# A change to a kernel

A Trainium2 kernel in raw Bass. Each change is traced through the code before it is run; then its result is given, and at the end why.

## The inputs

From the reference program:

~~~python
D_MODEL = 1024
BATCH = 1
SEQ = 256
DEPTH = 1
CHUNK = 64
D_MIX = D_MODEL
N_GROUPS = 4
GROUP_W = D_MIX // N_GROUPS
HEAD_DIM = 64
FOX_HEADS = GROUP_W // HEAD_DIM
FOX_DH = HEAD_DIM
Q_BLOCK = 128
FOX_BIAS_INIT = 2.0
GDN_HEADS = GROUP_W // HEAD_DIM
GDN_DK = HEAD_DIM
GDN_DV = HEAD_DIM
GDN_CONV = 4
HG_HEADS = GROUP_W // HEAD_DIM
HG_DK = HEAD_DIM
HG_DV = HEAD_DIM
HG_KW = HG_HEADS * HG_DK
GLA_HEADS = GROUP_W // HEAD_DIM
GLA_DV = HEAD_DIM
GLA_DK = HEAD_DIM // 2
GLA_KW = GLA_HEADS * GLA_DK
GLA_RANK = 16
GLA_NORM = 16.0
LA_BLOCK = 16
D_FF = ((8 * D_MODEL // 3 + 255) // 256) * 256
FFN_CONV = 3
EPS = 1e-6
IN_SIZES = (
    3 * GROUP_W, FOX_HEADS,
    3 * GROUP_W, GDN_HEADS, GDN_HEADS, GROUP_W,
    HG_KW, HG_KW, GROUP_W, GROUP_W,
    2 * GLA_KW, GROUP_W, GLA_RANK, GROUP_W,
)
IN_COLS = sum(IN_SIZES)
A_HEADS = 8
A_HEAD_DIM = 64
A_WIDTH = A_HEADS * A_HEAD_DIM
MOBA_BLOCK = 256
MOBA_TOPK = 3
MOBA_Q_CHUNK = 32
B_HEADS = 8
B_NOPE = 64
B_ROPE = 32
def setup_inputs(seed=0):
    out = dict(first_inputs(seed))
    for name, value in second_inputs(seed + 1).items():
        if name != "x":
            out[name + "_2"] = value
    return out
def setup_inputs(seed=0):
    import zlib
    import numpy as np
    out = dict(_drawn_inputs(seed))
    spreads = {}
    factors = {'fox_b_f': 19.006,
     'gla_b_gk': 4.737,
     'ffn_conv_b': 4.253,
     'mix_norm_g_2': 8.0,
     'q_norm_g_2': 8.0,
     'kv_norm_g_2': 8.0,
     'ffn_norm_g_2': 43.766,
     'final_norm_g_2': 7.497}
    for name, (base, spread) in spreads.items():
        noise = np.random.default_rng([zlib.crc32(name.encode()), seed]).standard_normal(out[name].shape)
        drawn = base * np.exp(spread * noise) if base else spread * noise
        out[name] = jnp.asarray(drawn.astype(out[name].dtype))
    for name, factor in factors.items():
        out[name] = (out[name] * factor).astype(out[name].dtype)
    return out
~~~

## The kernel

This version passes the check below. Parts that the changes do not touch are left out, as marked.

~~~python
import math
import numpy as np
import concourse.bass as bass
from concourse import mybir
F32 = mybir.dt.float32
F16 = mybir.dt.float16
I32 = mybir.dt.int32
U32 = mybir.dt.uint32
ALU = mybir.AluOpType
ACT = mybir.ActivationFunctionType
AX = mybir.AxisListType
DEBUG = ()
S = 256
D = 1024
DFF = 2816
EPS = 1e-6
BIG = 1e30
TWO_PI = 2.0 * math.pi
PI_A = 6.28125
PI_B = 0.00193500518798828125
PI_C = TWO_PI - PI_A - PI_B
ROUND = 12582912.0
SLOT = 2048
NSLOTS = 5
AHEAD = 10
FIRST = 8
OPENINGS = [4, 7, 15]
SIDE_AT = 25600
RELAYED = (2, 4, 6, 8, 10, 12)
W_UP = 64.0
X_UP = 16.0
G_UP = 1024.0
FIRST_COLS = [
    ("gdn_b", 4), ("gdn_a", 4), ("fox_f", 4), ("gla_gk", 16), ("hg_f", 256),
    ("hg_q", 256), ("gla_q", 128), ("gla_k", 128),
    ("hg_i", 256), ("gla_v", 256),
    ("fox_q", 256), ("fox_k", 256),
    ("fox_v", 256), ("gdn_z", 256),
    ("hg_g", 256), ("gla_g", 256),
]
FIRST_AT = {}
_o = 0
for _n, _w in FIRST_COLS:
    FIRST_AT[_n] = _o
    _o += _w
NP1 = _o
FIRST_GROUPS = [284, 512, 512, 512, 512, 512]
SECOND_GROUPS = [512] * 7 + [416]
NP2 = 4000
CONST_AT = {}
def constant_block():
    p = np.arange(128)[:, None]
    f = np.arange(128)[None, :]
    parts = []
    def put(name, a):
        CONST_AT[name] = (sum(x.shape[1] for x in parts), a.shape[1])
        parts.append(np.ascontiguousarray(a, dtype=np.float32))
    put("ident", (p == f) * 1.0)
    put("tri", (p <= f) * 1.0)
    put("ones", np.ones((128, 128)))
    put("iota", np.tile(np.arange(128.0), (128, 1)))
    put("half", np.full((128, 16), -0.5))
    freq_a = np.float32(10000.0) ** (-np.arange(0, 64, 2, dtype=np.float32) / np.float32(64))
    freq_b = np.float32(10000.0) ** (-np.arange(0, 32, 2, dtype=np.float32) / np.float32(32))
    put("freq", np.tile(np.concatenate([freq_a, freq_b])[None, :], (128, 1)))
    causal = np.where(f <= p, 0.0, -BIG)
    put("causal", np.concatenate([causal, np.zeros((128, 128)), causal], 1))
    put("striu", (p > f) * 1.0)
    put("tri64", (p <= f) * (p // 64 == f // 64) * 1.0)
    put("bd64", (p // 64 == f // 64) * 1.0)
    put("gmask", np.where((p <= f) & (p // 64 == f // 64), 0.0, -BIG))
    put("hm64", (p // 64 == np.arange(2)[None, :]) * 1.0)
# ... lines 73 to 76 left out
        same = p // b == f // b
# ... lines 78 to 81 left out
        same = p // b == f // b
# ... lines 83 to 86 left out
CONSTS = constant_block()
NCONST = CONSTS.shape[1]
COLS = [("norm1", 8), ("norm2", 8), ("mix", 8), ("ffn", 8), ("qn", 2), ("kvn", 1), ("foxq", 1), ("foxk", 1),
        ("gconv", 24), ("fconv", 132), ("fbias", 44)]
COL_AT = {}
# ... lines 92 to 95 left out
NCOLS = _o
ROWS = [("foxo", 64), ("gdno", 64), ("hgo", 64), ("glao", 64), ("alog", 4), ("dtb", 4), ("foxb", 4), ("glab", 128)]
ROW_AT = {}
# ... lines 99 to 102 left out
NROWS = _o
def n_pieces(widths):
    return [(g, half, w) for g, w in enumerate(widths) for half in range(2)]
class Lane:
    def __init__(self, eng, sem):
        self.e = eng
        self.sem = sem
        self.n = 0
        self.past = {}
    def wait(self, *marks):
        for m in marks:
            if m is None:
                continue
            if type(m) is list:
                self.wait(*m)
                continue
            sem, value = m
            if self.past.get(id(sem), 0) < value:
                self.e.wait_ge(sem, value)
                self.past[id(sem)] = value
    def mark(self, ins):
        ins.then_inc(self.sem, 1)
        self.n += 1
        return (self.sem, self.n)
    def now(self):
        return (self.sem, self.n)
class Banks:
    def __init__(self, tensors, pe):
        self.free = [(t, None) for t in tensors]
        self.pe = pe
    def take(self):
        t, m = self.free.pop(0)
        self.pe.wait(m)
        return t
    def give(self, t, m):
        self.free.append((t, m))
class Ring:
    def __init__(self, lane, tensor, sems, loads, after):
        self.lane, self.tensor, self.sems, self.loads = lane, tensor, sems, loads
        self.issued = 0
        self.taken = 0
        self.held, self.released = [], {}
        self.lane.wait(after)
        for _ in range(NSLOTS):
            self.issue(None)
    def issue(self, mark):
        if self.issued >= len(self.loads):
            return
        k = self.issued % NSLOTS
        src = self.loads[self.issued]
        self.lane.wait(mark)
        n = src.shape[1]
        self.lane.e.dma_start(self.tensor[:, k * SLOT:k * SLOT + n], src).then_inc(self.sems[k], 16)
        self.issued += 1
    def take(self):
        i = self.taken
        self.taken += 1
        self.held.append(i)
        k = i % NSLOTS
        n = self.loads[i].shape[1]
        return self.tensor[:, k * SLOT:k * SLOT + n], (self.sems[k], 16 * (i // NSLOTS + 1))
    def give(self, mark, i=None):
        i = self.held[0] if i is None else i
        self.held.remove(i)
        self.released[i] = mark
        while self.issued - NSLOTS in self.released:
            self.issue(self.released.pop(self.issued - NSLOTS))
class Splits:
    def __init__(self, ring, A, V, bufs, count, first, free=None):
        self.ring, self.A, self.V, self.bufs = ring, A, V, bufs
        self.count, self.filled, self.taken = count, 0, 0
        self.marks = []
        for _ in range(first):
            self.fill(free)
    def fill(self, free):
# ... lines 178 to 189 left out
        self.ring.give(m, i)
        self.marks.append((hi[:, 0:n], lo[:, 0:n], m))
    def take(self):
        self.taken += 1
        return self.marks[self.taken - 1]
    def give(self, mark):
        self.fill(mark)
class Arena:
    def __init__(self, tensor, size):
        self.t, self.size, self.at = tensor, size, 0
    def take(self, *shape):
        n = int(np.prod(shape))
        assert self.at + n <= self.size, (self.at, n, self.size)
        ap = self.t[:, self.at:self.at + n]
        self.at += n
        if len(shape) == 2:
            return ap.rearrange("p (a b) -> p a b", a=shape[0])
        if len(shape) == 3:
            return ap.rearrange("p (a b c) -> p a b c", a=shape[0], b=shape[1])
        return ap
    def reset(self):
        self.at = 0
def bc(ap, *shape):
    return ap.broadcast_to([ap.shape[0], *shape])
def program(nc, d, out, dbg):
    tensors = {}
    def sbuf(name, n, dt=F32):
        return nc.alloc_sbuf_tensor(name, [128, n], dt)
    V = Lane(nc.vector, nc.alloc_semaphore("vector_done"))
    A = Lane(nc.scalar, nc.alloc_semaphore("scalar_done"))
    P = Lane(nc.tensor, nc.alloc_semaphore("tensor_done"))
    G = Lane(nc.gpsimd, nc.alloc_semaphore("gpsimd_done"))
    Y = Lane(nc.sync, nc.alloc_semaphore("sync_done"))
    banks = Banks([nc.alloc_psum_tensor(f"bank{i}", [128, 512], F32) for i in range(8)], P)
# ... lines 224 to 226 left out
    X = sbuf("X", 2 * D)[:, :].rearrange("p (t n) -> p t n", t=2)
    HT = sbuf("HT", 2 * D)[:, :].rearrange("p (c n) -> p c n", c=8)
# ... lines 229 to 231 left out
    ARENA = 33920
    arena = Arena(sbuf("arena", ARENA), ARENA)
    def K(name):
        a, n = CONST_AT[name]
        return cst[:, a:a + n]
    def C(name, i=0, n=1):
        a, _ = COL_AT[name]
        return cols[:, a + i:a + i + n]
    def R(name):
        a, n = ROW_AT[name]
        return rows[:, a:a + n]
    ident = K("ident")
    ones = K("ones")
    s_in = nc.alloc_semaphore("inputs_landed")
    s_x = nc.alloc_semaphore("x_landed")
    s_rest = nc.alloc_semaphore("rest_landed")
    s_x1 = nc.alloc_semaphore("second_tile_landed")
# ... lines 249 to 259 left out
    def list_loads(flat, sizes):
        at = 0
        for n in sizes:
            loads.append(flat[at:at + 128 * n].rearrange("(p n) -> p n", p=128))
            at += 128 * n
# ... lines 265 to 280 left out
    ring = Ring(Y, ring_t, [nc.alloc_semaphore(f"slot{i}_landed") for i in range(NSLOTS)], loads, x_marks)
# ... lines 282 to 284 left out
    def copy_out(dst, src, after, scale=None):
        turn[0] += 1
        if turn[0] % 2:
            A.wait(after)
            if scale is None:
                return A.mark(nc.scalar.copy(dst, src))
            return A.mark(nc.scalar.activation(dst, src, ACT.Copy, scale=scale))
        V.wait(after)
        if scale is None:
            return V.mark(nc.vector.tensor_copy(dst, src))
        return V.mark(nc.vector.tensor_scalar(dst, src, scale, None, ALU.mult))
    def v(ins):
        return V.mark(ins)
    def a(ins):
        return A.mark(ins)
    nv, na, nt, ng = nc.vector, nc.scalar, nc.tensor, nc.gpsimd
    def power_mhalf(ap, after):
        n = ap.shape[-1]
        G.wait(after)
        return G.mark(ng.tensor_tensor(ap, ap, K("half")[:, 0:n], ALU.pow))
    def barrier():
        marks = [lane.now() for lane in (V, A, P, G)]
        for lane in (V, A, P, G):
            lane.wait(*marks)
        return marks
    def norm_to_T(src, marks, gain, dst, xs, between=None):
        ss = tempo.take(4)
        got = []
        def square(t):
            for hf in range(2):
                A.wait(marks[t][hf])
                hs_ = slice(hf * 512, (hf + 1) * 512)
                m = a(na.activation(xs[:, t, hs_], src[:, t, hs_], ACT.Square,
                                    accum_out=ss[:, 2 * t + hf:2 * t + hf + 1]))
            return m
        def scaled(t, m):
            s_ = ss[:, 2 * t:2 * t + 1]
            V.wait(m)
            m = v(nv.tensor_tensor(s_, s_, ss[:, 2 * t + 1:2 * t + 2], ALU.add))
            V.wait(m)
            m = v(nv.tensor_scalar(s_, s_, 1.0 / D, EPS, ALU.mult, ALU.add))
            m = power_mhalf(s_, m)
            A.wait(m)
            V.wait(m, marks[t])
            return [a(na.activation(xs[:, t, 0:512], src[:, t, 0:512], ACT.Copy, scale=s_)),
                    v(nv.tensor_scalar(xs[:, t, 512:1024], src[:, t, 512:1024], s_, None, ALU.mult))]
        def turned(t, m):
            for q in range(2):
# ... lines 333 to 338 left out
                for i in range(4):
# ... lines 340 to 342 left out
                    if q == 0:
                        A.wait(pm)
                        cm = a(na.activation(o_ap, i_ap, ACT.Copy, scale=C(gain, c)))
                    else:
                        V.wait(pm)
                        cm = v(nv.tensor_scalar(o_ap, i_ap, C(gain, c), None, ALU.mult))
# ... lines 349 to 357 left out
    def split_buffers(at):
        return [tuple(arena.t[:, a_:a_ + 1024].bitcast(F16) for a_ in (at + 2048 * k, at + 2048 * k + 1024))
                for k in range(4)]
    def whole_at(at):
        return arena.t[:, at:at + 2 * D].rearrange("p (t n) -> p t n", t=2)
    def halves_at(at):
        return [arena.t[:, at + 1024 * k:at + 1024 * (k + 1)].bitcast(F16).rearrange("p (c n) -> p c n", c=8)
                for k in range(2)]
    def split_T(src, marks, hi, lo):
        chunks = src.shape[1]
        done = []
        for t in range(2):
            for c0 in range(0, chunks, 4):
                at = (slice(None), slice(c0, c0 + 4), slice(t * 128, (t + 1) * 128))
                A.wait(marks[2 * t + c0 // 4])
                m = a(na.activation(hi[at], src[at], ACT.Copy, scale=X_UP))
                V.wait(m, marks)
                done.append(v(nv.scalar_tensor_tensor(out=lo[at], in0=src[at], scalar=X_UP, in1=hi[at],
                                                      op0=ALU.mult, op1=ALU.subtract)))
        return done
    UN = 1.0 / (W_UP * X_UP)
    def three(out_, stat, mov, start, stop):
        nt.matmul(out_, stat[0], mov[0], start=start, stop=False)
        nt.matmul(out_, stat[0], mov[1], start=False, stop=False)
        return nt.matmul(out_, stat[1], mov[0], start=False, stop=stop)
    def project_n(hT, h_marks, widths, sink, chunks=8, per=4, splits=None, step=8):
        for g, w in enumerate(widths):
            pieces = []
            for c0 in range(0, chunks, per):
                if splits:
                    h_, l_, m = splits.take()
                    pieces.append(([x_.rearrange("p (c n) -> p c n", n=w) for x_ in (h_, l_)], m))
                else:
                    ap, m = ring.take()
                    pieces.append((ap.rearrange("p (c n) -> p c n", n=w), m))
            for t in range(2):
                b = banks.take()
                P.wait(h_marks)
                ts_ = slice(t * 128, (t + 1) * 128)
                for c in range(chunks):
                    ap, m = pieces[c // per]
# ... lines 399 to 429 left out
    def to_heads_T(srcs, after, dst, rows_n, scale=None):
        marks = []
# ... lines 432 to 443 left out
        return marks
    def head_rstd(src, n_heads, width, after, mean=True, scale=1.0, sq=None):
        if sq is None:
            sq = arena.take(2, n_heads * width)
# ... lines 448 to 460 left out
    def heads(ap, w=64):
        return ap.rearrange("p t (h w) -> p t h w", w=w)
    def over(sc, w=64):
        return sc.unsqueeze(3).broadcast_to([128, sc.shape[1], sc.shape[2], w])
    def out_norm(o, o_mark, gain, dst, gate=None, gate_mark=None):
# ... lines 466 to 478 left out
        return m
    def attention(n_heads, qT, kT, vN, scale, o, bias=None, ready=None):
        sums = tempo.take(2 * n_heads)
        mx = tempo.take(2 * n_heads)
# ... lines 483 to 488 left out
        for h in range(n_heads):
# ... lines 490 to 513 left out
            b = banks.take()
            P.wait(em)
            for i in range(3):
                tr = nt.transpose(b[:, i * 128:(i + 1) * 128], sc[k][:, i * 128:(i + 1) * 128], ident)
# ... lines 518 to 534 left out
            if j == 3:
                h0 = h - 3
                V.wait(em)
                m = v(nv.reciprocal(rec[:, 2 * h0:2 * h0 + 8], sums[:, 2 * h0:2 * h0 + 8]))
                V.wait(m, pm)
# ... lines 540 to 548 left out
    def by_turns(*gens):
        live = list(gens)
        while live:
            for g in list(live):
                try:
                    next(g)
                except StopIteration:
                    live.remove(g)
                yield
    def run(*gens):
        for _ in by_turns(*gens):
            pass
    def soft_terms(dst, x, after):
        V.wait(after)
        m = v(nv.scalar_tensor_tensor(out=dst, in0=x, scalar=-1.0, in1=x, op0=ALU.mult, op1=ALU.min))
        A.wait(m)
        m = a(na.activation(dst, dst, ACT.Exp))
        A.wait(m)
        return a(na.activation(dst, dst, ACT.Ln, bias=1.0))
    def log_sigmoid(dst, x, after):
        m = soft_terms(dst, x, after)
        V.wait(m)
        return v(nv.scalar_tensor_tensor(out=dst, in0=x, scalar=0.0, in1=dst, op0=ALU.min, op1=ALU.subtract))
# ... lines 572 to 579 left out
    MIX = HT.rearrange("p c n -> p (c n)").rearrange("p (t n) -> p t n", t=2)
    p1_marks = [None] * 6
    def cols_of(name):
        at = FIRST_AT[name]
        return P1[:, :, at:at + dict(FIRST_COLS)[name]]
    state = {}
    def gdn_conv():
        cm = []
        def sink(piece, b, pm):
            A.wait(pm)
            for k in range(2):
                i, at = 2 * piece + k, k * 256
                am = a(na.activation(conv[:, i, :], b[:, at:at + 256], ACT.Copy, scale=C("gconv", 4 * i + 3)))
            for k in range(2):
                i, at = 2 * piece + k, k * 256
                last = am
                for j in (1, 2, 3):
                    V.wait(pm, last)
# ... lines 598 to 617 left out
    def first_projection():
        def sink(g, t, b, pm, un):
            at = sum(FIRST_GROUPS[:g])
            w = FIRST_GROUPS[g]
            m = copy_out(P1[:, t, at:at + w], b[:, 0:w], pm)
            banks.give(b, m)
            p1_marks[g] = (p1_marks[g] or []) + [m]
        yield from project_n(HT, h_marks, FIRST_GROUPS, sink, step=4)
    first = first_projection()
    run(gdn_conv())
    for _ in range(4):
        next(first)
    def gdn():
# ... lines 631 to 661 left out
        pm = P.mark(mm)
# ... lines 663 to 676 left out
        a(na.activation(eg.rearrange("p t h -> p (t h)"), Gc, ACT.Exp))
        em = a(na.activation(ach[0:64, :], ach[0:64, :], ACT.Exp))
        s_kb = tempo.take(2, 4)
        s_kg = tempo.take(2, 4)
        s_q = tempo.take(2, 4)
        s_qi = tempo.take(2, 4)
        s_ko = tempo.take(2, 4)
        V.wait(m1, mb, em)
        m = v(nv.tensor_tensor(s_kb, qk_r[:, :, 4:8], beta, ALU.mult))
        v(nv.tensor_tensor(s_ko, qk_r[:, :, 4:8], ek, ALU.mult))
# ... lines 687 to 697 left out
        G.wait(m)
        G.mark(ng.tensor_tensor(heads(kg), heads(k), over(s_kg), ALU.mult))
        G.mark(ng.tensor_tensor(heads(ko), heads(k), over(s_ko), ALU.mult))
        mg = G.mark(ng.tensor_tensor(heads(vb), heads(vv), over(beta), ALU.mult))
        kom = [arena.take(2, 256) for _ in range(2)]
        for j in range(2):
            G.wait(mg)
            mko = G.mark(ng.tensor_scalar(kom[j], ko, K("bd64")[:, 64 * j:64 * j + 1], None, ALU.mult))
        knT, kbT, qnT, qiT = (arena.take(8, 128) for _ in range(4))
        tm = []
# ... lines 708 to 712 left out
        for t in range(2):
# ... lines 714 to 729 left out
            AD = arena.take(4, 128)
            QK = arena.take(4, 128)
# ... lines 732 to 743 left out
        U = [arena.take(4, 128) for _ in range(2)]
        T = [arena.take(4, 128) for _ in range(2)]
# ... lines 746 to 748 left out
        def make_off(t, lev):
            AD, QK, m = tile[t]
            G.wait(m, off_free[t][lev - 2] if lev >= 2 else None)
            om[t][lev] = G.mark(ng.tensor_tensor(
                offs[t][lev % 2], AD, K(f"pair{lev}").unsqueeze(1).broadcast_to([128, 4, 128]), ALU.mult))
        for t in range(2):
# ... lines 755 to 834 left out
        for j in range(4):
            t, jj = j // 2, j % 2
            now, nxt = St[j % 2], St[(j + 1) % 2]
            if j == 0:
                new, vm = u[0], u_m[0]
            else:
                b = banks.take()
                P.wait(wm[t], s_m)
# ... lines 843 to 850 left out
            if j < 3:
# ... lines 852 to 857 left out
                if j == 0:
                    V.wait(pm)
                    m = v(nv.tensor_copy(nxt[0:64, :], b[0:64, 0:256]))
                else:
                    V.wait(s_m, pvn[(j + 1) % 2])
                    m = v(nv.tensor_tensor(nxt[0:64, :].rearrange("p (h w) -> p h w", h=4),
                                           now[0:64, :].rearrange("p (h w) -> p h w", h=4),
                                           ach[0:64, 4 * j:4 * j + 4].unsqueeze(2).broadcast_to([64, 4, 64]),
                                           ALU.mult))
                    V.wait(m, pm)
                    m = v(nv.tensor_tensor(nxt[0:64, :], nxt[0:64, :], b[0:64, 0:256], ALU.add))
                banks.give(b, m)
                next_m = m
            b = banks.take()
            P.wait(vm, tile[t][2])
            for h in range(4):
                if j > 0:
                    nt.matmul(b[:, h * 64:(h + 1) * 64], qiT[0:64, 4 * t + h, :], now[0:64, h * 64:(h + 1) * 64],
                              start=True, stop=False)
                mm = nt.matmul(b[:, h * 64:(h + 1) * 64], tile[t][1][:, h, :], new[:, h * 64:(h + 1) * 64],
                               start=(j == 0), stop=True)
            pm = P.mark(mm)
            pvn[j % 2] = pm
            A.wait(pm)
            m = a(na.copy(o[64 * jj:64 * jj + 64, t, :], b[64 * jj:64 * jj + 64, 0:256]))
            banks.give(b, m)
            o_m.append(m)
            s_m = next_m
            yield
        z = qi
        A.wait(p1_marks[4])
        zm = a(na.activation(z, cols_of("gdn_z"), ACT.Silu))
        state["gdn_o"] = (o, o_m)
        state["mix1"] = out_norm(o, o_m, "gdno", MIX[:, :, 256:512], z, zm)
    def blocks_T(srcs, after, dst):
        marks = []
        for k0 in range(0, len(srcs), 2):
            b = banks.take()
            P.wait(after)
            n = min(2, len(srcs) - k0)
            for k in range(n):
                for t in range(2):
                    tr = nt.transpose(b[:, (2 * k + t) * 128:(2 * k + t + 1) * 128], srcs[k0 + k][t], ident)
            pm = P.mark(tr)
            cm = copy_out(dst[:, k0:k0 + n, :], b[:, 0:n * 256].rearrange("p (k n) -> p k n", k=n), pm)
            banks.give(b, cm)
            marks.append(cm)
        return marks
    def decayed(nb, qT, kT, t_marks, loga, l_mark, vN, v_mark, hm, done):
        hpb = 4 // nb
        kTm = arena.take(4, 256)
        km = []
        for h in range(4):
            G.wait(t_marks)
            km = G.mark(ng.tensor_scalar(kTm[:, h, :], kT[:, h // hpb, :], K(hm)[:, h % hpb:h % hpb + 1],
                                         None, ALU.mult))
        AT = [arena.take(4, 128) for _ in range(2)]
        E = [arena.take(nb, 256) for _ in range(2)]
        Q = [arena.take(nb, 256) for _ in range(2)]
        Kl = [arena.take(4, 256) for _ in range(2)]
        q_free = [None, None]
        am = [None, None]
        for t in range(2):
            b = banks.take()
            P.wait(km, t_marks)
            for h in range(4):
                mm = nt.matmul(b[:, h * 128:(h + 1) * 128], kTm[:, h, t * 128:(t + 1) * 128],
                               qT[:, h // hpb, t * 128:(t + 1) * 128], start=True, stop=True)
            pm = P.mark(mm)
            V.wait(pm)
            am[t] = v(nv.tensor_tensor(AT[t], b[:, :].rearrange("p (h n) -> p h n", h=4),
                                       ident.unsqueeze(1).broadcast_to([128, 4, 128]), ALU.mult))
            banks.give(b, am[t])
        yield
        for lev in range(8):
            k = lev % 2
            b = banks.take()
            P.wait(l_mark)
            for i in range(nb):
                for t in range(2):
                    span = K(f"span{lev}") if lev < 7 else (K("striu") if t == 0 else K("tri"))
                    mm = nt.matmul(b[:, i * 256 + t * 128:i * 256 + (t + 1) * 128],
                                   loga[:, t, i * 128:(i + 1) * 128], span, start=True, stop=True)
            pm = P.mark(mm)
            A.wait(pm, q_free[k])
            em = a(na.activation(E[k], b[:, 0:nb * 256].rearrange("p (i n) -> p i n", i=nb), ACT.Exp))
            banks.give(b, em)
            V.wait(em, q_free[k], t_marks)
            qm = v(nv.tensor_tensor(Q[k], qT, E[k], ALU.mult))
            G.wait(em, q_free[k])
            half = []
            for h in range(4):
                if h % 2:
                    V.wait(km)
                    half.append(v(nv.tensor_tensor(Kl[k][:, h, :], kTm[:, h, :], E[k][:, h // hpb, :], ALU.mult)))
                else:
                    half.append(G.mark(ng.tensor_tensor(Kl[k][:, h, :], kTm[:, h, :], E[k][:, h // hpb, :],
                                                        ALU.mult)))
            yield
            if lev < 7:
                for t in range(2):
                    b = banks.take()
                    P.wait(qm, half)
                    for h in range(4):
                        mm = nt.matmul(b[:, h * 128:(h + 1) * 128], Kl[k][:, h, t * 128:(t + 1) * 128],
                                       Q[k][:, h // hpb, t * 128:(t + 1) * 128], start=True, stop=True)
                    pm = P.mark(mm)
                    V.wait(pm, am[t])
                    am[t] = v(nv.copy_predicated(
                        AT[t], K(f"pair{lev}").bitcast(I32).unsqueeze(1).broadcast_to([128, 4, 128]),
                        b[:, :].rearrange("p (h n) -> p h n", h=4)))
                    banks.give(b, am[t])
            else:
                XT = arena.take(4, 128)
                b = banks.take()
                P.wait(qm, half)
                for h in range(4):
                    mm = nt.matmul(b[:, h * 128:(h + 1) * 128], Kl[k][:, h, 0:128], Q[k][:, h // hpb, 128:256],
                                   start=True, stop=True)
                pm = P.mark(mm)
                xm = copy_out(XT, b[:, :].rearrange("p (h n) -> p h n", h=4), pm)
                banks.give(b, xm)
            q_free[k] = pm
            yield
        b = banks.take()
        P.wait(am, xm, v_mark)
        for h in range(4):
            nt.matmul(b[:, h * 64:(h + 1) * 64], AT[0][:, h, :], vN[:, 0, h * 64:(h + 1) * 64], start=True, stop=True)
            nt.matmul(b[:, 256 + h * 64:256 + (h + 1) * 64], XT[:, h, :], vN[:, 0, h * 64:(h + 1) * 64],
                      start=True, stop=False)
            mm = nt.matmul(b[:, 256 + h * 64:256 + (h + 1) * 64], AT[1][:, h, :], vN[:, 1, h * 64:(h + 1) * 64],
                           start=False, stop=True)
        pm = P.mark(mm)
        o = arena.take(2, 256)
        A.wait(pm)
        m = a(na.copy(o, b[:, :].rearrange("p (t n) -> p t n", t=2)))
        banks.give(b, m)
        done(o, m)
        yield
    def hgrn():
        f = cols_of("hg_f")
        la = side.take(2, 256)
        kin = side.take(2, 256)
        q = side.take(2, 256)
        lm = log_sigmoid(la, f, p1_marks[0])
        A.wait(p1_marks[1])
        m = a(na.activation(kin, f, ACT.Sigmoid, scale=-1.0))
        m = a(na.activation(q, cols_of("hg_q"), ACT.Silu))
        V.wait(m)
        m = v(nv.tensor_scalar(q, q, 0.125, None, ALU.mult))
        yield
        qT, kT = side.take(2, 256), side.take(2, 256)
        tm = blocks_T([[q[:, t, i * 128:(i + 1) * 128] for t in range(2)] for i in range(2)], m, qT)
        tm += blocks_T([[kin[:, t, i * 128:(i + 1) * 128] for t in range(2)] for i in range(2)], m, kT)
        yield READY
        g = arena.take(2, 256)
        A.wait(p1_marks[5])
        gm = a(na.activation(g, cols_of("hg_g"), ACT.Silu))
        def done(o, m):
            state["mix2"] = out_norm(o, m, "hgo", MIX[:, :, 512:768], g, gm)
        yield from decayed(2, qT, kT, tm, la, lm, cols_of("hg_i"), p1_marks[2], "hm64", done)
    def gla():
        b = banks.take()
        P.wait(p1_marks[0])
        for t in range(2):
            tr = nt.transpose(b[0:16, t * 128:(t + 1) * 128], cols_of("gla_gk")[:, t, :], ident)
        pm = P.mark(tr)
# ... lines 1025 to 1035 left out
        pm = P.mark(mm)
# ... lines 1037 to 1048 left out
        yield
        qT, kT = side.take(1, 256), side.take(1, 256)
        tm = blocks_T([[q[:, t, :] for t in range(2)]], m, qT)
        tm += blocks_T([[cols_of("gla_k")[:, t, :] for t in range(2)]], p1_marks[1], kT)
        yield READY
        g = arena.take(2, 256)
        A.wait(p1_marks[5])
        gm = a(na.activation(g, cols_of("gla_g"), ACT.Silu))
        def done(o, m):
            state["mix3"] = out_norm(o, m, "glao", MIX[:, :, 768:1024], g, gm)
        yield from decayed(1, qT, kT, tm, la, lm, cols_of("gla_v"), p1_marks[2], "hm32", done)
    def fox():
        q, k = cols_of("fox_q"), cols_of("fox_k")
        at = FIRST_AT["fox_q"]
# ... lines 1063 to 1065 left out
        m = v(nv.tensor_tensor(heads(qk), heads(qk), over(r), ALU.mult))
        qT, kT = side.take(8, 128), side.take(8, 128)
        tm = to_heads_T([q[:, t, h * 64:(h + 1) * 64] for h in range(4) for t in range(2)], m, qT, 64, C("foxq"))
        tm += to_heads_T([k[:, t, h * 64:(h + 1) * 64] for h in range(4) for t in range(2)], m, kT, 64, C("foxk"))
        yield
        xf = tempo.take(2, 4)
# ... lines 1072 to 1092 left out
        o = arena.take(2, 256)
        yield from attention(4, lambda h: qT[0:64, 2 * h:2 * h + 2, :].rearrange("p t n -> p (t n)"),
                             lambda h: kT[0:64, 2 * h:2 * h + 2, :].rearrange("p t n -> p (t n)"),
                             lambda h, t: cols_of("fox_v")[:, t, h * 64:(h + 1) * 64], 0.125, o,
                             bias=lambda h: crow[0:1, h, :], ready=[tm, cm, p1_marks[4]])
        state["mix0"] = out_norm(o, marks_out[-1], "foxo", MIX[:, :, 0:256])
    s_gk = nc.alloc_semaphore("w_gk_landed")
    READY = 1
    def until_ready(steps):
        while next(steps) != READY:
            yield
    def projection_and_openings():
        for i, _ in enumerate(first):
            yield
            if i in OPENINGS:
                yield from until_ready(mixers[OPENINGS.index(i)])
    barrier()
    arena.at = mixers_at
    side = Arena(arena.t, ARENA)
    side.at = SIDE_AT
# ... lines 1113 to 1116 left out
    arena.at = mixers_at - 1536
# ... lines 1118 to 1120 left out
    def whole_T(src, after, dst, chunks):
        marks = []
        for t in range(2):
            for c0 in range(0, chunks, 4):
# ... lines 1125 to 1132 left out
                banks.give(b, m)
                marks.append(m)
        return marks
    x_marks[:] = [[], []]
    def add_to_x(g, t, b, pm, un):
        V.wait(pm)
        m = v(nv.tensor_tensor(X[:, t, g * 512:(g + 1) * 512], X[:, t, g * 512:(g + 1) * 512], b[:, :], ALU.add))
        banks.give(b, m)
        x_marks[t].append(m)
    def dump(name, ap, marks):
        if name in dbg:
            s = nc.alloc_semaphore("dbg_" + name)
            A.wait(marks)
            nc.scalar.dma_start(dbg[name], ap).then_inc(s, 16)
            A.wait((s, 16))
# ... lines 1148 to 1150 left out
    arena.at = 512
    act = arena.take(22, 256)
    us = [arena.take(2, 256) for _ in range(4)]
    MT = arena.take(8, 256)
# ... lines 1155 to 1159 left out
    def add_but_last(g, t, b, pm, un):
        if (g, t) == (1, 1):
            held.append((g, t, b, pm, un))
        else:
            add_to_x(g, t, b, pm, un)
    def add_held():
        while held:
            add_to_x(*held.pop(0))
    def out_product(hT, hT_marks, bufs, count):
        x_marks[:] = [[], []]
        steps = project_n(hT, hT_marks, [512, 512], add_but_last)
        for _ in range(3):
            next(steps)
        splits = Splits(ring, A, V, bufs, count, 2)
        run(steps)
        return splits
# ... lines 1176 to 1184 left out
    def ffn_sink(i, b, pm):
        u_ = us[i % 4]
        A.wait(pm, us_free[i % 4], tap_mark)
        for k in range(2):
            blk, at = i + 22 * k, k * 256
            am = a(na.activation(u_[:, k, :], b[:, at:at + 256], ACT.Identity, scale=C("fconv", 3 * blk + 2),
                                 bias=C("fbias", blk)))
        for k in range(2):
            blk, at = i + 22 * k, k * 256
            last = am
            for j in (1, 2):
                V.wait(pm, last)
# ... lines 1197 to 1204 left out
        G.wait(sm, last)
        gm = G.mark(ng.tensor_tensor(act[:, i, :], u_[:, 0, :], u_[:, 1, :], ALU.mult))
        us_free[i % 4] = gm
        act_marks.append(gm)
    for _ in range(2):
# ... lines 1210 to 1212 left out
    arena.at = 0
# ... lines 1214 to 1217 left out
    s_pos = nc.alloc_semaphore("positions_landed")
# ... lines 1219 to 1248 left out
    for q in range(11):
        ap, m = ring.take()
        w = ap.rearrange("p (c n) -> p c n", c=2)
        P.wait(m, act_marks[2 * q:2 * q + 2])
        order = [(c, t) for c in range(2) for t in range(2)] if q < 10 else [(c, t) for t in range(2) for c in range(2)]
        for c, t in order:
            k = 2 * q + c
# ... lines 1256 to 1260 left out
        pm = P.mark(mm)
        ring.give(pm)
    tile_done = [first_done, pm]
    def add_tile(t):
        for hf in range(2):
            add_to_x(hf, t, xb[2 * t + hf], tile_done[t], None)
# ... lines 1267 to 1273 left out
    arena.at = 512
    P2 = arena.take(2, NP2)
    p2_marks = []
    def sink2(g, t, b, pm, un):
        g += second_at[0]
        w = SECOND_GROUPS[g]
        m = copy_out(P2[:, t, g * 512:g * 512 + w], b[:, 0:w], pm, un)
        banks.give(b, m)
        p2_marks.append(m)
    def rope(t, buf, n_heads, stride, at, half, f0, after):
        x = buf[:, t, :].rearrange("p (h w) -> p h w", w=stride)
        x1 = x[:, :, at:at + half]
        x2 = x[:, :, at + half:at + 2 * half]
        c_ = cos[:, t, f0:f0 + half].unsqueeze(1).broadcast_to([128, n_heads, half])
        s_ = sin[:, t, f0:f0 + half].unsqueeze(1).broadcast_to([128, n_heads, half])
        tmp = [rtmp[i][:, 0:n_heads * half].rearrange("p (h w) -> p h w", w=half) for i in range(4)]
        V.wait(after, rot_mark)
        v(nv.tensor_tensor(tmp[0], x1, c_, ALU.mult))
# ... lines 1292 to 1301 left out
    before = arena.at
# ... lines 1303 to 1306 left out
    arena.at = before
    second_at[0] = 4
    second = project_n(HT, h_marks, SECOND_GROUPS[4:], sink2)
    def moba():
        m = [rope(t, P2[:, :, 0:1024], 16, 64, 0, 32, 0, p2_marks[0:4]) for t in range(2)]
        qT, kT = arena.take(16, 128), arena.take(16, 128)
        q, k = P2[:, :, 0:512], P2[:, :, 512:1024]
        tm = to_heads_T([q[:, t, h * 64:(h + 1) * 64] for h in range(8) for t in range(2)], m, qT, 64)
        yield
        tm += to_heads_T([k[:, t, h * 64:(h + 1) * 64] for h in range(8) for t in range(2)], m, kT, 64)
        yield
        yield from attention(8, lambda h: qT[0:64, 2 * h:2 * h + 2, :].rearrange("p t n -> p (t n)"),
                             lambda h: kT[0:64, 2 * h:2 * h + 2, :].rearrange("p t n -> p (t n)"),
                             lambda h, t: P2[:, t, 1024 + h * 64:1024 + (h + 1) * 64], 0.125, YA,
                             ready=[tm, p2_marks[4:6]])
        state["ya"] = marks_out[-1]
    def latent():
        cq, ckv = P2[:, :, 1536:1792], P2[:, :, 1792:1920]
        rq, m1 = head_rstd(cq, 1, 256, p2_marks[6:8])
        rk, m2 = head_rstd(ckv, 1, 128, p2_marks[6:8])
        qT, kT = arena.take(16, 128), arena.take(16, 128)
        wq = qT.rearrange("p k n -> p (k n)")[:, 0:1536]
        wkv = kT.rearrange("p k n -> p (k n)")[:, 0:1024]
        s_lat = nc.alloc_semaphore("latent_weights_landed")
        nc.gpsimd.dma_start(wq, d["w_q_n"].rearrange("(p n) -> p n", p=128)).then_inc(s_lat, 16)
# ... lines 1332 to 1339 left out
        for t in range(2):
# ... lines 1341 to 1346 left out
            for i in range(3):
                gcol = C("qn", i) if i < 2 else C("kvn")
                cm2 = v(nv.tensor_scalar(cT[:, i, t * 128:(t + 1) * 128], b[:, i * 128:(i + 1) * 128], gcol, None,
                                         ALU.mult))
# ... lines 1351 to 1353 left out
        QN = arena.take(2, 768)
        KV = arena.take(2, 1024)
        KF = arena.take(2, 768)
        wq = wq.rearrange("p (c n) -> p c n", c=2)
        qm, kvm = [], []
# ... lines 1359 to 1401 left out
    YA, YB = arena.take(2, 512), arena.take(2, 512)
# ... lines 1403 to 1413 left out
    def sink_a(g, t, b, pm, un):
        V.wait(pm, gm)
        ap = gates[:, t, g * 512:(g + 1) * 512]
        m_ = v(nv.tensor_tensor(ap, ap, b[:, :], ALU.mult))
        banks.give(b, m_)
        mm_marks.append(m_)
    def sink_b(g, t, b, pm, un):
        V.wait(pm, gm)
        ap = gates[:, t, 1024 + g * 512:1024 + (g + 1) * 512]
        m_ = v(nv.tensor_tensor(ap, ap, b[:, :], ALU.mult))
        banks.give(b, m_)
        V.wait(m_, mm_marks)
        dst = gates[:, t, g * 512:(g + 1) * 512]
        mm_marks.append(v(nv.tensor_tensor(dst, dst, ap, ALU.add)))
# ... lines 1428 to 1439 left out
    GW = [arena.take(32, 256)]
# ... lines 1441 to 1445 left out
    arena.at = first_E_at
    first_E = [arena.take(2, 256) for _ in range(FIRST)]
    arena.at = topk_at
    def E_of(q):
        return first_E[q] if q < FIRST else main_E[(q - FIRST) % AHEAD]
    qT = arena.take(16, 256)
# ... lines 1452 to 1457 left out
    at0, _ = CONST_AT["causal"]
# ... lines 1459 to 1464 left out
        at = topk_at + 1024 * k
        oh1.append(arena.t[:, at:at + 1024].bitcast(F16).rearrange("p (t n) -> p t n", t=16))
    for k in range(4):
        at = topk_at + 6144 + 512 * k
        oh2.append(arena.t[:, at:at + 512].bitcast(F16).rearrange("p (s t n) -> p s t n", s=2, t=16))
    x_split = split_T(HT, h_marks, xh, xl)
    for _ in range(2):
# ... lines 1472 to 1474 left out
    def query_sink(i, b, pm):
        m_ = copy_out(qT[:, 2 * i:2 * i + 2, :], b[:, :].rearrange("p (k n) -> p k n", k=2), pm, UN)
        banks.give(b, m_)
        q_marks.append(m_)
    run(products_t(splits, 8, (xh, xl), x_split, query_sink))
    barrier()
    arena.at = after_q
# ... lines 1482 to 1607 left out
    def weigh(Q, s, relay=False):
# ... lines 1609 to 1651 left out
    def gelu(q, b, um, scale):
        e = E_of(q)
        A.wait(um, w_marks.get(q - AHEAD) if q >= FIRST + AHEAD else None)
        m = a(na.activation(e, b[:, :].rearrange("p (j n) -> p j n", j=2), ACT.Gelu, scale=scale))
        banks.give(b, m)
        return m
# ... lines 1658 to 1673 left out
    def all_of(*gens):
        for g in gens:
            yield from g
# ... lines 1677 to 1686 left out
    def split(ap, mark, hi, lo, free):
        A.wait(mark, free)
        m_ = a(na.activation(hi, ap, ACT.Copy, scale=W_UP))
        V.wait(m_, free)
        return v(nv.scalar_tensor_tensor(out=lo, in0=ap, scalar=W_UP, in1=hi, op0=ALU.mult, op1=ALU.subtract))
    def prepare(n):
# ... lines 1693 to 1701 left out
        Q = n // 16
# ... lines 1703 to 1705 left out
        hm = a(na.copy(Wh[k], e))
        G.wait(hm, wb_free[k])
        w_marks[n] = G.mark(ng.tensor_tensor(Wl[k], e, Wh[k], ALU.subtract))
    gain = arena.t[:, first_E_at:first_E_at + D]
    s_fg = nc.alloc_semaphore("final_gain_landed")
    prepare(0)
    for q in range(64):
        k = q % 2
        Q = q // 16
# ... lines 1715 to 1751 left out
        pm = P.mark(mm)
# ... lines 1753 to 1758 left out
    s_out = nc.alloc_semaphore("out_stored")
# ... lines 1760 to 1781 left out
def lay_n(w, widths, per=4):
    chunks = w.shape[0] // 128
    v = w.reshape(chunks, 128, -1)
    flat, at = [], 0
    for g in widths:
        for c0 in range(0, chunks, per):
            flat.append(v[c0:c0 + per, :, at:at + g].transpose(1, 0, 2).ravel())
        at += g
    return np.concatenate(flat)
def kernel(**inputs):
# ... lines 1792 to 1798 left out
    at, part = 0, {}
# ... lines 1800 to 1803 left out
    def col(a, k):
        return np.ascontiguousarray(a.reshape(k, 128).T)
    def pad(a):
        return np.concatenate([a, np.zeros(128 - a.size, a.dtype)])[:, None]
# ... lines 1808 to 1813 left out
    row = np.concatenate([x["fox_on_g"][0], x["gdn_on_g"][0], x["hg_on_g"][0], x["gla_on_g"][0], x["gdn_a_log"][0],
                          x["gdn_dt_bias"][0], x["fox_b_f"][0], x["gla_b_gk"][0]])
# ... lines 1816 to 1820 left out
    arrays = {
# ... lines 1822 to 1824 left out
        "rows": np.tile(row[None, :], (128, 1)),
# ... lines 1826 to 1842 left out
        "final_g": np.tile(x["final_norm_g_2"][None, :], (128, 1)),
# ... lines 1844 to 1846 left out
    for name, arr in arrays.items():
        arr = np.ascontiguousarray(arr)
        sent[f"in_{name}"] = arr
        d[name] = nc.dram_tensor(f"in_{name}", arr.shape, mybir.dt.from_np(arr.dtype), kind="ExternalInput").ap()
    out = nc.dram_tensor("out_0", (1, S, D), F32, kind="ExternalOutput").ap()
    dbg = {n: nc.dram_tensor("dbg_" + n, (128, 2, w), F32, kind="ExternalOutput").ap() for n, w in DEBUG}
# ... lines 1853 to 1856 left out
~~~

## The check

Each version is built for the chip and then run in the instruction-level simulator with its race detector on. The run must end, and the outputs must be finite and agree with the reference within bounds. A version can fail by a data race, a semaphore race, a deadlock, NaN or inf, wrong values, a read of memory that it has not written, or a refusal by the build. The simulator fills memory that was never written with NaN and refuses most reads of bytes that still belong to an earlier tile. The race detector takes semaphore waits and drains, with what follows from them, as order. Queue order serves between TensorE's matmuls and transposes, except in the row-tile case below; on another engine it does not order a compute instruction's write after an earlier compute instruction's read, whatever the distance. It also counts as data races, when nothing orders them, two engines on one PSUM bank and 32-partition quadrant, reads included; two matmuls from different row tiles of one tiling mode into one bank and quadrant; and two Pool instructions in which different Q7 cores both read or both write the same 16 partitions, the cores being counted from each operand's start partition. A wait on an engine's compute instruction covers its earlier compute instructions. Most reads of SBUF or PSUM bytes last written under another tensor's name are refused, padding included.

## Change 1, to the kernel above

~~~diff
--- before.py
+++ after.py
@@ -24,7 +24,7 @@
 NSLOTS = 5
 AHEAD = 10
 FIRST = 8
-OPENINGS = [4, 7, 15]
+OPENINGS = [6, 11, 18]
 SIDE_AT = 25600
 RELAYED = (2, 4, 6, 8, 10, 12)
 W_UP = 64.0
@@ -905,29 +905,33 @@
         return marks
     def decayed(nb, qT, kT, t_marks, loga, l_mark, vN, v_mark, hm, done):
         hpb = 4 // nb
-        kTm = arena.take(4, 256)
-        km = []
-        for h in range(4):
-            G.wait(t_marks)
-            km = G.mark(ng.tensor_scalar(kTm[:, h, :], kT[:, h // hpb, :], K(hm)[:, h % hpb:h % hpb + 1],
-                                         None, ALU.mult))
         AT = [arena.take(4, 128) for _ in range(2)]
-        E = [arena.take(nb, 256) for _ in range(2)]
-        Q = [arena.take(nb, 256) for _ in range(2)]
-        Kl = [arena.take(4, 256) for _ in range(2)]
+        E, Q, Kl = ([arena.take(nb, 256) for _ in range(2)] for _ in range(3))
+        def head(x_, h, tokens):
+            width = 128 // hpb
+            r0 = (h % hpb) * width
+            return x_[r0:r0 + width, h // hpb, tokens]
         q_free = [None, None]
         am = [None, None]
+        def products(keys, queries, marks):
+            P.wait(marks)
+            bs = [banks.take() for _ in range(2)]
+            pm = None
+            for r in range(hpb):
+                P.wait(pm)
+                for t in range(2):
+                    ts_ = slice(t * 128, (t + 1) * 128)
+                    for h in range(r, 4, hpb):
+                        mm = nt.matmul(bs[t][:, h * 128:(h + 1) * 128], head(keys, h, ts_), head(queries, h, ts_),
+                                       start=True, stop=True)
+                pm = P.mark(mm)
+            return bs, pm
+        bs, pm = products(kT, qT, t_marks)
         for t in range(2):
-            b = banks.take()
-            P.wait(km, t_marks)
-            for h in range(4):
-                mm = nt.matmul(b[:, h * 128:(h + 1) * 128], kTm[:, h, t * 128:(t + 1) * 128],
-                               qT[:, h // hpb, t * 128:(t + 1) * 128], start=True, stop=True)
-            pm = P.mark(mm)
             V.wait(pm)
-            am[t] = v(nv.tensor_tensor(AT[t], b[:, :].rearrange("p (h n) -> p h n", h=4),
+            am[t] = v(nv.tensor_tensor(AT[t], bs[t][:, :].rearrange("p (h n) -> p h n", h=4),
                                        ident.unsqueeze(1).broadcast_to([128, 4, 128]), ALU.mult))
-            banks.give(b, am[t])
+            banks.give(bs[t], am[t])
         yield
         for lev in range(8):
             k = lev % 2
@@ -944,37 +948,28 @@
             banks.give(b, em)
             V.wait(em, q_free[k], t_marks)
             qm = v(nv.tensor_tensor(Q[k], qT, E[k], ALU.mult))
-            G.wait(em, q_free[k])
-            half = []
-            for h in range(4):
-                if h % 2:
-                    V.wait(km)
-                    half.append(v(nv.tensor_tensor(Kl[k][:, h, :], kTm[:, h, :], E[k][:, h // hpb, :], ALU.mult)))
-                else:
-                    half.append(G.mark(ng.tensor_tensor(Kl[k][:, h, :], kTm[:, h, :], E[k][:, h // hpb, :],
-                                                        ALU.mult)))
+            G.wait(em, q_free[k], t_marks)
+            half = G.mark(ng.tensor_tensor(Kl[k], kT, E[k], ALU.mult))
             yield
             if lev < 7:
+                bs, pm = products(Kl[k], Q[k], [qm, half])
                 for t in range(2):
-                    b = banks.take()
-                    P.wait(qm, half)
-                    for h in range(4):
-                        mm = nt.matmul(b[:, h * 128:(h + 1) * 128], Kl[k][:, h, t * 128:(t + 1) * 128],
-                                       Q[k][:, h // hpb, t * 128:(t + 1) * 128], start=True, stop=True)
-                    pm = P.mark(mm)
                     V.wait(pm, am[t])
                     am[t] = v(nv.copy_predicated(
                         AT[t], K(f"pair{lev}").bitcast(I32).unsqueeze(1).broadcast_to([128, 4, 128]),
-                        b[:, :].rearrange("p (h n) -> p h n", h=4)))
-                    banks.give(b, am[t])
+                        bs[t][:, :].rearrange("p (h n) -> p h n", h=4)))
+                    banks.give(bs[t], am[t])
             else:
                 XT = arena.take(4, 128)
                 b = banks.take()
                 P.wait(qm, half)
-                for h in range(4):
-                    mm = nt.matmul(b[:, h * 128:(h + 1) * 128], Kl[k][:, h, 0:128], Q[k][:, h // hpb, 128:256],
-                                   start=True, stop=True)
-                pm = P.mark(mm)
+                pm = None
+                for r in range(hpb):
+                    P.wait(pm)
+                    for h in range(r, 4, hpb):
+                        mm = nt.matmul(b[:, h * 128:(h + 1) * 128], head(Kl[k], h, slice(0, 128)),
+                                       head(Q[k], h, slice(128, 256)), start=True, stop=True)
+                    pm = P.mark(mm)
                 xm = copy_out(XT, b[:, :].rearrange("p (h n) -> p h n", h=4), pm)
                 banks.give(b, xm)
             q_free[k] = pm
~~~

### Trace

1. Hunks in order.
   - `OPENINGS` goes from `[4, 7, 15]` to `[6, 11, 18]`, so the mixers' openings are emitted at later steps of `first`.
   - In `decayed`, `kTm`, its four Pool multiplies and `km` go. `E, Q, Kl` become two buffers each of `(nb, 256)`, and `head` slices partitions.
   - `products` takes two banks at once and loops row groups `r`, with `P.wait(pm)` between them. The diagonal pass uses it with `kT, qT`.
   - In the levels, `Kl[k]` is one Pool multiply of `kT` by `E[k]`. Levels 0 to 6 call `products`. Level 7 has its own `r` loop into one bank. `q_free[k] = pm` stays.

2. Is index 18 ever reached? `first` is `project_n` with `step=4` over six groups, two token tiles and eight chunks. The yield line is left out. `out_product` uses the default step 8 and takes three steps before the held `(1, 1)` piece, which fits one yield per tile at step 8 and so two per tile at step 4. That makes 24 steps. `for _ in range(4): next(first)` uses four and leaves i = 0..19, so 18 exists, with one step after it.

3. Are `p1_marks` filled when an opening reads them? A missing mark would be `None` and mean no wait.
   - Column sums: group 0 is 4+4+4+16+256 = 284; group 1 holds `hg_q`, `gla_q`, `gla_k`; group 3 holds `fox_q`, `fox_k`.
   - Group 1 is finished by step 8 (i = 3) and group 3 by step 16 (i = 11). Every opening moves later (4 to 6, 7 to 11, 15 to 18), so no mark available before is lost. The order of the `mixers` list is left out.
   - `gdn` reads `p1_marks[4]` at its end while taking turns with this generator. Group 4 ends at step 20 (i = 15), and the same two openings precede it as before, so its sink is emitted no later. The `p1_marks[5]` reads come after `yield READY`, outside the opening.

4. Does `head` select the same mathematics as the mask did?
   - `hgrn`: `nb = 2`, `hpb = 2`, `width = 64`. Head 0 is rows 0:64 block 0, head 1 rows 64:128 block 0, head 2 rows 0:64 block 1, head 3 rows 64:128 block 1. The old mask was `hm64` column `h % 2` on block `h // 2`, the same rows.
   - `gla`: `nb = 1`, `hpb = 4`, `width = 32`; head h is rows 32h..32h+31 of block 0. The definition of `hm32` is left out, but `GLA_DK = 32` and transposed 128-column q and k put head h on exactly those rows.
   - Removed rows contributed products with a zero key, so the sum is unchanged.

5. Shapes. `kT` is `[128, nb, 256]` in both mixers, and so are `E[k]`, `Q[k]` and `Kl[k]`. The multiply matches element for element. A `head` slice with tokens `0:128` is `[64 or 32, 128]` for both stationary and moving operand. Each output is `[128, 128]`; four per bank are 512 fp32, exactly one 2 KiB bank.

6. Are the start partitions legal? `hgrn` uses 0 and 64; `gla` uses 0, 32, 64 and 96. The Trainium skill's TensorE page permits row positions 0/32/64/96 and shows four K=32 row tiles, including one at 96, with full output width. Both operands of each call start on the same partition, and each output starts at partition 0. Whether the builder derives position 96 without an explicit argument is not shown. It stays a residual risk, with no printed line against it.

7. Do different row tiles meet in one bank? This is the sharp hazard of the new form.
   - `hgrn`, r = 0: heads 0 and 2 into `bs[0]`, then `bs[1]`, all on rows 0:64. `pm = P.mark(mm)` marks the last. r = 1 begins with `P.wait(pm)`, a real wait on P's own count, then heads 1 and 3 write on rows 64:128.
   - `gla`: r = 0, 1, 2, 3 write one head per bank, each behind the previous mark. A wait on the last matmul covers the earlier ones.
   - `Lane.wait` skips only when `past` already holds that value. Each new `pm` is one higher than any earlier P mark, so the wait is emitted.
   - Level 7 has the same structure with `pm = None` before the loop; for r = 0 nothing is needed, since the bank was just taken.
   - Bank reuse: `banks.take` waits for the evacuation mark, and the evacuator waited for its `pm`, so the last row tile of the old use is finished.

8. Flags: each product is a single `start=True, stop=True` matmul. The PSUM page says `first_mm` clears the bank's bits but not its data. No group in that bank is left accumulating, and the quarters' columns are disjoint. Head 0's result survives head 1's start.

9. PSUM readers: for t = 0, does V read `bs[0]` while P still writes? `products` returns the last `pm`, after both banks and all r, and both reads follow `V.wait(pm)`. Can the pool be empty? Two are taken at once instead of one, and both are given back before the next yield. `decayed` itself holds no bank across a yield. How many attention and other generators hold is partly left out; of eight banks, one more held is small. In the opening phase `project_n` may hold one bank at i = 6 or 18, as at the old i = 4.

10. Buffer reuse, levels 0, 2 and 7.
    - Level 0: `q_free[0]` is `None`; `A` fills `E[0]`; V waits `em, q_free, t_marks`; G waits the same, which covers `kT`, whose copies may be on ScalarE or VectorE. P waits `[qm, half]`; the nested list and single tuple marks both suit `Lane.wait`.
    - Level 2: A rewrites `E[0]` after `q_free[0]`, the level-0 `pm`. That matmul followed `qm` and `half`, so V's and G's reads of `E[0]` are complete, and P's reads of `Q[0]` and `Kl[0]` too. V and G also wait it.
    - Level 7: k = 1, `q_free[1]` from level 5; the final `pm` covers all four heads, and `XT` is copied after it. The end waits `am, xm, v_mark`.

11. The removed `km` waits: did anything else lean on them? V no longer writes any half of `Kl`, so its `V.wait(km)` has no reader left. P's `km` wait guarded `kTm` only; the diagonal now waits `t_marks`, covering `qT` and `kT`. `kT` is now read until level 7 rather than only at the start, so its lifetime is a question. It lies in `side` at 25600 and up, beside `qT`, which was already read through level 7.

12. Does the arena move onto it? Counted up to `o`, `hgrn` used 512+1024+1024+1024+1024+2048+512+512 = 7680 floats and now uses 5632; `gla` drops from 6656 (512+1024+1024+512+512+2048+512+512 = 6656) to 4096. The tops fall, so nothing new climbs toward `SIDE_AT`. `AT` is wholly written by the identity multiply before `copy_predicated`; `E`, `Q`, `Kl` are fully written before use.

13. The Pool multiply has operands from partition 0 over 128 partitions, all in SBUF, so each Q7 core keeps to its own 16 partitions. This is legal, and no cross-core pair arises.

14. Weighing: no fault was found. The riskiest new access is the row group r = 1 writing into a bank just written by row group r = 0, closed by `P.wait(pm)` inside both `r` loops. What remains is the builder's handling of partition 96, free banks, and the left-out yields. The forecast is that the version passes.

Verdict before the run: it passes the check (chance of passing: 84 in 100).

### Result

The version passed the check.

## Why change 1 passed

A near version failed with a data race:

~~~text
PsumBankConflict: PSUM bank conflict (core 0): PE WRITE(bank7) and the earlier PE WRITE(bank7) both use PSUM bank 7, partitions 0-31, and nothing orders them: the earlier instruction is PE instruction #477 and engine PE is only synchronized with PE instructions through #476. PSUM collision: two Tensor Engine matmuls from different row tiles (stationary operands at SBUF partitions 0 and 32, tiling mode 32x128) write the same PSUM bank quadrant (partitions 0-127 and 0-127) without ordering. The PE array runs different row tiles of one tiling mode concurrently; on trn2 this is NRT error 1004 (PSUM_COLLISION) at 4 or more fp32 columns per matmul and silently wrong sums at 1-2 columns.
[cut]
~~~

From that version to this one:

~~~diff
--- before.py
+++ after.py
@@ -914,15 +914,23 @@
         q_free = [None, None]
         am = [None, None]
+        def products(keys, queries, marks):
+            P.wait(marks)
+            bs = [banks.take() for _ in range(2)]
+            pm = None
+            for r in range(hpb):
+                P.wait(pm)
+                for t in range(2):
+                    ts_ = slice(t * 128, (t + 1) * 128)
+                    for h in range(r, 4, hpb):
+                        mm = nt.matmul(bs[t][:, h * 128:(h + 1) * 128], head(keys, h, ts_), head(queries, h, ts_),
+                                       start=True, stop=True)
+                pm = P.mark(mm)
+            return bs, pm
+        bs, pm = products(kT, qT, t_marks)
         for t in range(2):
-            b = banks.take()
-            P.wait(t_marks)
-            for h in range(4):
-                ts_ = slice(t * 128, (t + 1) * 128)
-                mm = nt.matmul(b[:, h * 128:(h + 1) * 128], head(kT, h, ts_), head(qT, h, ts_), start=True, stop=True)
-            pm = P.mark(mm)
             V.wait(pm)
-            am[t] = v(nv.tensor_tensor(AT[t], b[:, :].rearrange("p (h n) -> p h n", h=4),
+            am[t] = v(nv.tensor_tensor(AT[t], bs[t][:, :].rearrange("p (h n) -> p h n", h=4),
                                        ident.unsqueeze(1).broadcast_to([128, 4, 128]), ALU.mult))
-            banks.give(b, am[t])
+            banks.give(bs[t], am[t])
         yield
         for lev in range(8):
@@ -945,25 +953,22 @@
             yield
             if lev < 7:
+                bs, pm = products(Kl[k], Q[k], [qm, half])
                 for t in range(2):
-                    b = banks.take()
-                    P.wait(qm, half)
-                    for h in range(4):
-                        ts_ = slice(t * 128, (t + 1) * 128)
-                        mm = nt.matmul(b[:, h * 128:(h + 1) * 128], head(Kl[k], h, ts_), head(Q[k], h, ts_),
-                                       start=True, stop=True)
-                    pm = P.mark(mm)
                     V.wait(pm, am[t])
                     am[t] = v(nv.copy_predicated(
                         AT[t], K(f"pair{lev}").bitcast(I32).unsqueeze(1).broadcast_to([128, 4, 128]),
-                        b[:, :].rearrange("p (h n) -> p h n", h=4)))
-                    banks.give(b, am[t])
+                        bs[t][:, :].rearrange("p (h n) -> p h n", h=4)))
+                    banks.give(bs[t], am[t])
             else:
                 XT = arena.take(4, 128)
                 b = banks.take()
                 P.wait(qm, half)
-                for h in range(4):
-                    mm = nt.matmul(b[:, h * 128:(h + 1) * 128], head(Kl[k], h, slice(0, 128)),
-                                   head(Q[k], h, slice(128, 256)), start=True, stop=True)
-                pm = P.mark(mm)
+                pm = None
+                for r in range(hpb):
+                    P.wait(pm)
+                    for h in range(r, 4, hpb):
+                        mm = nt.matmul(b[:, h * 128:(h + 1) * 128], head(Kl[k], h, slice(0, 128)),
+                                       head(Q[k], h, slice(128, 256)), start=True, stop=True)
+                    pm = P.mark(mm)
                 xm = copy_out(XT, b[:, :].rearrange("p (h n) -> p h n", h=4), pm)
                 banks.give(b, xm)
~~~

The change drops the zero-masked full-height key `kTm` and slices partitions with `head`. In `gla`, heads 0 to 3 then use row tiles at partitions 0, 32, 64 and 96; in `hgrn` they use 0 and 64. All four heads still write one PSUM bank, each in its own 128 columns. Disjoint columns do not help, because the message and the PSUM page both treat the bank and quadrant as the unit. The TensorE tiling passage quoted there leaves ordering of row tiles to software.

The order comes from `for r in range(hpb):` with `P.wait(pm)` at its top and `pm = P.mark(mm)` at its end, so every group of one row tile is complete before the next starts. Both token tiles of a group share one wait.

The near version ran `for h in range(4):` with no wait between heads. Its message reports stationary operands at partitions 0 and 32, mode 32x128, which fits the 32-row heads of `gla`. PE was synchronized only through #476 while #477 wrote bank7. The diagonal product is the likely site, since it comes first in `decayed`; the message names no source line. The level products and the level 7 product lacked the same order.

The trace in hindsight. The forecast was right, and step 7 decided it: it runs the `r` loop for both mixers, finds one row tile per group, and closes each boundary with the emitted `P.wait(pm)`. The recounts hold: 24 projection steps with i = 0..19 left, arena use up to `o` 7680 to 5632 and 6656 to 4096. The pass settles, for the build and simulator, the doubt about partition 96 in step 6 and the bank count in step 9. Steps 2, 3 and 9 rested partly on the left-out body of `project_n` and on other generators, and step 4 inferred the layout of `hm32`. The chip itself was not run.

To carry over. When masked full-height matmuls become partition-sliced ones that share a PSUM bank, list the start partition of each head's stationary operand and check that a semaphore wait or an explicit drain separates every two different row tiles of one tiling mode writing that bank and quadrant, disjoint columns included.
